# A change to a kernel

A Trainium2 kernel in Tile. Each change is traced through the code before it is run; then its result is given, and at the end why.

## The reference

~~~python
import jax, jax.numpy as jnp
from jax import lax
import numpy as np
D_MODEL = 1024
BATCH = 1
SEQ = 2048
DEPTH = 1
N_MIXERS = 2
N_MEM = 256
MIX_WIDTH = D_MODEL
MEM_HEADS = 4
MEM_WIDTH = MIX_WIDTH // 4
MEM_HEAD_DIM = MEM_WIDTH // MEM_HEADS
MAIN_WIDTH = MIX_WIDTH - MEM_WIDTH
MLA_HEADS = 12
QK_NOPE = 64
QK_ROPE = 32
V_HEAD = MAIN_WIDTH // MLA_HEADS
Q_LORA = (3 * D_MODEL) // 8
KV_LORA = D_MODEL // 4
ROPE_THETA = 10000.0
Q_BLOCK = 128
FNET_GROUPS = 4
FNET_GROUP_DIM = MAIN_WIDTH // FNET_GROUPS
EPS = 1e-6
MLA_IN = Q_LORA + KV_LORA + QK_ROPE + MEM_WIDTH + MIX_WIDTH
FNET_IN = MAIN_WIDTH + MEM_WIDTH + MIX_WIDTH
kernel_name = "hybrid_mla_fnet_memory_encoder"
def rmsnorm(x, g):
    xf = x.astype(jnp.float32)
    y = xf * lax.rsqrt(jnp.mean(xf * xf, axis=-1, keepdims=True) + EPS)
    return (y * g.astype(jnp.float32)).astype(x.dtype)
def rope_tables(positions):
    inv_freq = 1.0 / (ROPE_THETA ** (jnp.arange(0, QK_ROPE, 2, dtype=jnp.float32) / QK_ROPE))
    ang = positions.astype(jnp.float32)[..., None] * inv_freq
    return jnp.cos(ang), jnp.sin(ang)
def apply_rope(t, cos, sin):
    tf = t.astype(jnp.float32)
    t1, t2 = tf[..., : QK_ROPE // 2], tf[..., QK_ROPE // 2:]
    return jnp.concatenate([t1 * cos - t2 * sin, t2 * cos + t1 * sin], axis=-1).astype(t.dtype)
def mla_attention(q_nope, q_rope, k_nope, k_rope, v):
    B, S, H, _ = q_nope.shape
    nb = S // Q_BLOCK
    scale = 1.0 / float(np.sqrt(QK_NOPE + QK_ROPE))
    def to_blocks(t):
        return jnp.moveaxis(t.reshape((B, nb, Q_BLOCK) + t.shape[2:]), 1, 0)
    def one_block(args):
        qn, qr = args
        s = (jnp.einsum('bqhd,bkhd->bhqk', qn, k_nope)
             + jnp.einsum('bqhr,bkr->bhqk', qr, k_rope)).astype(jnp.float32) * scale
        p = jax.nn.softmax(s, axis=-1).astype(v.dtype)
        return jnp.einsum('bhqk,bkhd->bqhd', p, v)
    out = lax.map(one_block, (to_blocks(q_nope), to_blocks(q_rope)))
    return jnp.moveaxis(out, 0, 1).reshape(B, S, H * V_HEAD)
def memory_cross_attention(q_mem, mem, mem_norm_g, w_mem_kv):
    B, S, _ = q_mem.shape
    q = q_mem.reshape(B, S, MEM_HEADS, MEM_HEAD_DIM)
    kv = (rmsnorm(mem, mem_norm_g) @ w_mem_kv).reshape(B, mem.shape[1], 2, MEM_HEADS, MEM_HEAD_DIM)
    k, v = kv[:, :, 0], kv[:, :, 1]
    s = jnp.einsum('bshd,bmhd->bhsm', q, k).astype(jnp.float32) * (1.0 / float(np.sqrt(MEM_HEAD_DIM)))
    p = jax.nn.softmax(s, axis=-1).astype(v.dtype)
    return jnp.einsum('bhsm,bmhd->bshd', p, v).reshape(B, S, MEM_WIDTH)
def mla_layer(x, mem, cos, sin, norm_g, w_in, q_norm_g, kv_norm_g, w_uq, w_ukv,
              mem_norm_g, w_mem_kv, w_out):
    B, S, _ = x.shape
    h = rmsnorm(x, norm_g)
    proj = h @ w_in
    o1 = Q_LORA
    o2 = o1 + KV_LORA
    o3 = o2 + QK_ROPE
    o4 = o3 + MEM_WIDTH
    c_q, c_kv, k_rope = proj[..., :o1], proj[..., o1:o2], proj[..., o2:o3]
    q_mem, gate = proj[..., o3:o4], proj[..., o4:]
    q = (rmsnorm(c_q, q_norm_g) @ w_uq).reshape(B, S, MLA_HEADS, QK_NOPE + QK_ROPE)
    kv = (rmsnorm(c_kv, kv_norm_g) @ w_ukv).reshape(B, S, MLA_HEADS, QK_NOPE + V_HEAD)
    q_nope = q[..., :QK_NOPE]
    q_rope = apply_rope(q[..., QK_NOPE:], cos[:, :, None, :], sin[:, :, None, :])
    k_nope, v = kv[..., :QK_NOPE], kv[..., QK_NOPE:]
    k_rope = apply_rope(k_rope, cos, sin)
    attn = mla_attention(q_nope, q_rope, k_nope, k_rope, v)
    mem_out = memory_cross_attention(q_mem, mem, mem_norm_g, w_mem_kv)
    branch = jnp.concatenate([attn, mem_out], axis=-1) * jax.nn.silu(gate)
    return x + branch @ w_out
def fnet_layer(x, mem, norm_g, w_in, w_fnet, mem_norm_g, w_mem_kv, w_out):
    B, S, _ = x.shape
    h = rmsnorm(x, norm_g)
    proj = h @ w_in
    f = proj[..., :MAIN_WIDTH].reshape(B, S, FNET_GROUPS, FNET_GROUP_DIM).astype(jnp.float32)
    q_mem = proj[..., MAIN_WIDTH:MAIN_WIDTH + MEM_WIDTH]
    gate = proj[..., MAIN_WIDTH + MEM_WIDTH:]
    spec = jnp.fft.fft2(f, axes=(1, 3), norm='ortho').real
    mixed = jnp.einsum('bsgc,gcd->bsgd', spec, w_fnet.astype(jnp.float32))
    mixed = mixed.reshape(B, S, MAIN_WIDTH).astype(x.dtype)
    mem_out = memory_cross_attention(q_mem, mem, mem_norm_g, w_mem_kv)
    branch = jnp.concatenate([mixed, mem_out], axis=-1) * jax.nn.silu(gate)
    return x + branch @ w_out
def setup_inputs(seed: int = 0) -> dict:
    key = jax.random.key(seed)
    ks = jax.random.split(key, 24)
    f32 = jnp.float32
    def w(k, shape, fan_in):
        return jax.random.normal(k, shape, f32) * (fan_in ** -0.5)
    def gain(k, n):
        return 1.0 + 0.02 * jax.random.normal(k, (n,), f32)
    x = jax.random.normal(ks[0], (BATCH, SEQ, D_MODEL), f32)
    mem = jax.random.normal(ks[1], (BATCH, N_MEM, D_MODEL), f32)
    offsets = jax.random.randint(ks[2], (BATCH, 1), 0, 1024, dtype=jnp.int32)
    positions = (jnp.arange(SEQ, dtype=jnp.int32)[None, :] + offsets).astype(jnp.int32)
    return {
        "x": x,
        "mem": mem,
        "positions": positions,
        "norm_g_l0": gain(ks[3], D_MODEL),
        "w_in_l0": w(ks[4], (D_MODEL, MLA_IN), D_MODEL),
        "q_norm_g_l0": gain(ks[5], Q_LORA),
        "kv_norm_g_l0": gain(ks[6], KV_LORA),
        "w_uq_l0": w(ks[7], (Q_LORA, MLA_HEADS * (QK_NOPE + QK_ROPE)), Q_LORA),
        "w_ukv_l0": w(ks[8], (KV_LORA, MLA_HEADS * (QK_NOPE + V_HEAD)), KV_LORA),
        "mem_norm_g_l0": gain(ks[9], D_MODEL),
        "w_mem_kv_l0": w(ks[10], (D_MODEL, 2 * MEM_WIDTH), D_MODEL),
        "w_out_l0": w(ks[11], (MIX_WIDTH, D_MODEL), MIX_WIDTH),
        "norm_g_l1": gain(ks[12], D_MODEL),
        "w_in_l1": w(ks[13], (D_MODEL, FNET_IN), D_MODEL),
        "w_fnet_l1": w(ks[14], (FNET_GROUPS, FNET_GROUP_DIM, FNET_GROUP_DIM), FNET_GROUP_DIM),
        "mem_norm_g_l1": gain(ks[15], D_MODEL),
        "w_mem_kv_l1": w(ks[16], (D_MODEL, 2 * MEM_WIDTH), D_MODEL),
        "w_out_l1": w(ks[17], (MIX_WIDTH, D_MODEL), MIX_WIDTH),
        "final_norm_g": gain(ks[18], D_MODEL),
    }
def reference(x, mem, positions,
              norm_g_l0, w_in_l0, q_norm_g_l0, kv_norm_g_l0, w_uq_l0, w_ukv_l0,
              mem_norm_g_l0, w_mem_kv_l0, w_out_l0,
              norm_g_l1, w_in_l1, w_fnet_l1, mem_norm_g_l1, w_mem_kv_l1, w_out_l1,
              final_norm_g):
    cos, sin = rope_tables(positions)
    for i in range(DEPTH):
        if i % N_MIXERS == 0:
            x = mla_layer(x, mem, cos, sin, norm_g_l0, w_in_l0, q_norm_g_l0, kv_norm_g_l0,
                          w_uq_l0, w_ukv_l0, mem_norm_g_l0, w_mem_kv_l0, w_out_l0)
        else:
            x = fnet_layer(x, mem, norm_g_l1, w_in_l1, w_fnet_l1,
                           mem_norm_g_l1, w_mem_kv_l1, w_out_l1)
    return rmsnorm(x, final_norm_g)
_drawn_inputs = setup_inputs
def setup_inputs(seed=0):
    import zlib
    import numpy as np
    out = dict(_drawn_inputs(seed))
    spreads = {}
    factors = {'norm_g_l0': 8.0,
     'q_norm_g_l0': 8.0,
     'kv_norm_g_l0': 8.0,
     'mem_norm_g_l0': 8.0,
     'final_norm_g': 2.903}
    for name, (base, spread) in spreads.items():
        noise = np.random.default_rng([zlib.crc32(name.encode()), seed]).standard_normal(out[name].shape)
        drawn = base * np.exp(spread * noise) if base else spread * noise
        out[name] = __import__('jax').numpy.asarray(drawn.astype(out[name].dtype))
    for name, factor in factors.items():
        out[name] = (out[name] * factor).astype(out[name].dtype)
    return out
~~~

## The kernel

This version passes the check below. Parts that the changes do not touch are left out, as marked.

~~~python
from contextlib import ExitStack
import concourse.bass as bass
import concourse.tile as tile
from concourse import mybir
from concourse.masks import make_identity
from concourse._compat import with_exitstack
F16 = mybir.dt.float16
F32 = mybir.dt.float32
BF16 = mybir.dt.bfloat16
I32 = mybir.dt.int32
AF = mybir.ActivationFunctionType
ALU = mybir.AluOpType
AX = mybir.AxisListType
PSUM = bass.MemoryType.PSUM
P = 128
SEQ = 2048
# ... lines 17 to 22 left out
NOPE = 64
ROPE = 32
QKD = NOPE + ROPE
VD = 64
# ... lines 27 to 31 left out
NA = QL + ROPE
NB = KVL + QMEM
NPT = NT // 2
GATE = 1024
EPS = 1e-6
CH = 512
NCH = SEQ // CH
TPC = CH // P
WS = 64.0
IWS = 1.0 / WS
# ... lines 42 to 54 stand in the diff
MROW = 64.0
INV_FREQ = [1.0, 0.5623413324356079, 0.3162277638912201, 0.17782793939113617,
            0.10000000149011612, 0.05623412877321243, 0.03162277862429619, 0.017782794311642647,
            0.009999999776482582, 0.005623413249850273, 0.003162277862429619, 0.0017782794311642647,
            0.0010000000474974513, 0.000562341301701963, 0.0003162277862429619, 0.00017782794020604342]
PI = 3.141592653589793
TWO_PI_PARTS = [6.28125, 0.0019354820251464844, -1.7484555314695172e-07]
MAGIC = 12582912.0
@with_exitstack
def kernel_body(ctx: ExitStack, tc: tile.TileContext, a, out: bass.AP):
# ... lines 65 to 69 left out
    sb = ctx.enter_context(tc.tile_pool(name="sb", bufs=1))
    ps = ctx.enter_context(tc.tile_pool(name="ps", bufs=1, space=PSUM))
    pin = [False]
    class Ordered:
        def __init__(self, eng):
            self.eng = eng
        def __getattr__(self, name):
            f = getattr(self.eng, name)
            def g(*args, **kw):
                ins = f(*args, **kw)
                if pin[0]:
                    tc.keep_in_program_order(ins)
                return ins
            return g
# ... lines 84 to 97 stand in the diff
        if strict[0]:
            tc.keep_in_program_order(ins)
        return ins
    def transpose(o, i):
        ins = nc.tensor.transpose(o, i, ident)
        if strict[0]:
            tc.keep_in_program_order(ins)
    def stt(o, i0, s, i1, op0, op1):
        vec.scalar_tensor_tensor(out=o, in0=i0, scalar=s, in1=i1, op0=op0, op1=op1)
    def tsc(o, i, s1, s2, op0, op1):
        vec.tensor_scalar(out=o, in0=i, scalar1=s1, scalar2=s2, op0=op0, op1=op1)
    def acopy(o, i, scale=1.0):
        act.activation(o, i, AF.Copy, scale=scale)
    def evac_hilo(hi, lo, p, scale=1.0):
        acopy(hi, p, scale)
        if scale == 1.0:
            vec.tensor_tensor(lo, p, hi, op=ALU.subtract)
        else:
            stt(lo, p, scale, hi, ALU.mult, ALU.subtract)
# ... lines 117 to 122 left out
    ident16 = sb.tile([P, P], F16, name="ident16")
    vec.tensor_copy(ident16, ident)
    mh = sb.tile([P, 4, QKD + 2], F16, name="mrow")
    gps.memset(mh, 0.0)
    def max_row(dim, mr, k):
        tsc(mh[:, :, dim], mr, 1.0 / MROW, k, ALU.mult, ALU.add)
        pr = PT("m")
        for n in range(4):
            mm(pr[0:dim + 1, n * P:(n + 1) * P], mh[:, n, 0:dim + 1], ident16, n == 0, n == 3)
# ... lines 132 to 134 left out
    cT = sb.tile([P, 10, SEQ], F16, name="cT")
# ... lines 136 to 139 left out
    def rsqrt(v, r, t):
# ... lines 141 to 143 left out
        else:
            vec.tensor_tensor(t, r, r, op=ALU.mult)
            vec.tensor_tensor(t, t, v, op=ALU.mult)
        tsc(t, t, -0.5, 1.5, ALU.mult, ALU.add)
        vec.tensor_tensor(r, r, t, op=ALU.mult)
    def rsqrt_on(eng, v, r, t):
        gps.tensor_tensor(r, v, mhalf[:, 0:v.shape[-1]], op=ALU.pow)
        eng.tensor_tensor(t, r, r, op=ALU.mult)
        eng.tensor_tensor(t, t, v, op=ALU.mult)
        eng.tensor_scalar(out=t, in0=t, scalar1=-0.5, scalar2=1.5, op0=ALU.mult, op1=ALU.add)
        eng.tensor_tensor(r, r, t, op=ALU.mult)
    def rms_rows(src, junk, n, scale=1.0):
        st = T("st", [P, 4], F32)
        act.activation(junk, src, AF.Square, scale=scale, accum_out=st[:, 0:1])
        tsc(st[:, 1:2], st[:, 0:1], 1.0 / n, EPS, ALU.mult, ALU.add)
        rsqrt(st[:, 1:2], st[:, 2:3], st[:, 3:4])
        return st[:, 2:3]
    def row_norm(xn):
        hT = T("B", [P, 2, NK, P], F16)
        r = rms_rows(xn, hT[:, 0].rearrange("p k t -> p (k t)").bitcast(BF16), DM)
        vec.tensor_scalar(out=xn, in0=xn, scalar1=r, scalar2=None, op0=ALU.mult)
        return hT
    def row_T(xn, hT, scale=1.0):
        for hf in range(2):
            pt = PT("m")
# ... lines 169 to 172 left out
            evac_hilo(hT[:, 0, hf * 4:hf * 4 + 4, :], hT[:, 1, hf * 4:hf * 4 + 4, :], p3, scale)
    def split_w(hi, lo, src, s=WS):
        acopy(hi, src, s)
        stt(lo, src, s, hi, ALU.mult, ALU.subtract)
    def rope(t1, t2, c, s, pa, pb, pc):
        gps.tensor_tensor(pa, t1, c, op=ALU.mult)
        gps.tensor_tensor(pb, t2, s, op=ALU.mult)
        gps.tensor_tensor(pc, t1, s, op=ALU.mult)
        gps.tensor_tensor(t1, pa, pb, op=ALU.subtract)
        gps.tensor_tensor(pa, t2, c, op=ALU.mult)
        gps.tensor_tensor(t2, pa, pc, op=ALU.add)
# ... lines 184 to 187 left out
    def load_xT(t, cs=slice(0, DM)):
        if t not in raws:
            raws[t] = T("B", [P, DM], F32)
        load(raws[t][:, cs], a["xT"][t][:, cs])
    def load_w1(k):
        W1r[k] = T("B", [P, NW1], F32)
# ... lines 194 to 204 left out
    vec.tensor_scalar(out=gcol, in0=gcol, scalar1=WS, scalar2=None, op0=ALU.mult)
    rt = sb.tile([P, NT, 3], F32, name="rt")
    def stats(t):
        xs = T("V", [P, DM], F32)
        load(xs, x[t * P:(t + 1) * P, :])
        st = T("st", [P, 4], F32)
        act.activation(xs, xs, AF.Square, accum_out=st[:, 0:1])
        eng = vec if t < DVE_TO else gps
        eng.tensor_scalar(out=st[:, 1:2], in0=st[:, 0:1], scalar1=1.0 / DM, scalar2=EPS, op0=ALU.mult, op1=ALU.add)
        rsqrt_on(eng, st[:, 1:2], st[:, 2:3], st[:, 3:4])
        eng.tensor_scalar(out=rt[:, t, 0:1], in0=st[:, 2:3], scalar1=XW, scalar2=None, op0=ALU.mult)
# ... lines 216 to 226 left out
        vec.tensor_scalar(out=kf, in0=kf, scalar1=-MAGIC, scalar2=None, op0=ALU.add)
# ... lines 228 to 237 left out
        eng.tensor_tensor(dst[1], src, dst[0], op=ALU.subtract)
# ... lines 239 to 243 left out
    def x_steps(i):
# ... lines 245 to 251 left out
        def first():
# ... lines 253 to 275 left out
    def prod_mm(ps_, i, an, wn, start, stop, blk, cols=None, js=range(4), fill=None):
# ... lines 277 to 292 left out
    A = {}
# ... lines 294 to 345 left out
    def a_tile(c, j):
        if (c, j) not in A:
            A[(c, j)] = T("B", [P, TPC, 256], F32)
        return A[(c, j)]
# ... lines 350 to 353 left out
    rows = {}
    krT = [None]
    krn = [None]
    def post_norm(t, p, n, o, g):
        eng = vec if t < DVE_TO else gps
        st = T("st", [P, 4], F32)
        junk = rows[t][:, NA + KVL:NA + KVL + QL // 2].bitcast(BF16)
        act.activation(junk[:, 0:n], p, AF.Square, scale=rt[:, t, 0:1], accum_out=st[:, 0:1])
        eng.tensor_scalar(out=st[:, 1:2], in0=st[:, 0:1], scalar1=1.0 / n, scalar2=EPS, op0=ALU.mult, op1=ALU.add)
        rsqrt_on(eng, st[:, 1:2], st[:, 2:3], st[:, 3:4])
        eng.tensor_scalar(out=st[:, 2:3], in0=st[:, 2:3], scalar1=rt[:, t, 0:1], scalar2=None, op0=ALU.mult)
# ... lines 365 to 377 left out
    def post_b(t):
# ... lines 379 to 392 left out
        jobs = [(cT[:, :, t * P:(t + 1) * P], n.rearrange("p j c -> p (j c)"))]
        if i == TPC - 1:
            c = t // TPC
            jobs += [(krT[hl][:, c * CH:(c + 1) * CH].rearrange("p (j c) -> p j c", j=TPC),
                      krn[0][:, hl].rearrange("p j c -> p (j c)")) for hl in range(2)]
        late.append((point[0] + 6, jobs))
    late = []
    def post_c():
        while late and late[0][0] <= point[0]:
            for o, i in late.pop(0)[1]:
# ... lines 403 to 407 left out
    def load_mem(m):
        memT[m] = T("B", [P, DM], F32)
# ... lines 410 to 416 left out
    def load_wmem(j):
        wf = T("V", [P, 2, 2 * QMEM], F32)
        load(wf, a["w_mem_kv_l0"][j * 256:(j + 1) * 256, :].rearrange("(k p) c -> p k c", p=P))
        wt = wms[j] = T("B", [P, 2, 2, 2 * QMEM], F16)
# ... lines 421 to 425 left out
    def mem_acc(h, q):
        if h == 0 and q == 0:
            kmem[0] = T("V", [P, 2, 2, 2, NMEM], F16)
            gps.memset(kmem[0][NOPE:NOPE + 1, :, :, 1, :], -MROW)
            vmem[0] = T("cn", [P, 2, MHEADS, 2 * VD + 1], F16)
            gps.memset(vmem[0][:, :, :, 2 * VD:2 * VD + 1], 1.0 / BS)
        if q == 0:
            wms["p"] = (PT("pv"), PT("pv"))
        pp = wms["p"]
        for k in range(q * 4, q * 4 + 4):
            for m in range(2):
                mT = memT[m]
                for i in range(2):
# ... lines 439 to 450 left out
                    for n, (l, r) in enumerate(terms):
                        mm(o, l, r, st and n == 0, k == NK - 1 and n == 2)
        if q == 1:
            for i in range(2):
# ... lines 455 to 460 left out
                else:
                    p3 = pp[i][:, 0:QMEM].rearrange("p (h d) -> p h d", h=MHEADS)
                    evac_hilo(vmem[0][:, i, :, VD:2 * VD], vmem[0][:, i, :, 0:VD], p3, IWS)
    class Group:
        pass
    def max_steps(g):
        steps = []
        nkb = max(1, g.nkeys // 512)
        w = min(512, g.nkeys)
        g.mcol = None
        def part(qt, kb):
            def f():
                if g.mcol is None:
                    g.mcol = T("st", [P, TPC, nkb], F32)
                pm = PT("m")
                mm(pm[:, 0:w], g.qhi[0:g.kd, qt * P:(qt + 1) * P], g.khi(kb * w, w), True, True)
                vec.tensor_reduce(g.mcol[:, qt, kb:kb + 1], pm[:, 0:w], axis=AX.X, op=ALU.max)
            return f
        def fin():
            mr = T("st", [P, TPC], F32)
            if nkb > 1:
                vec.tensor_reduce(mr, g.mcol, axis=AX.X, op=ALU.max)
            else:
                vec.tensor_copy(mr, g.mcol.rearrange("p a b -> p (a b)"))
            acopy(g.qhi[g.dim:g.dim + 1, :], max_row(g.dim, mr, -LN16 / (g.scale * MROW)))
        for qt in range(TPC):
            for kb in range(nkb):
                steps.append(part(qt, kb))
# ... lines 489 to 518 stand in the diff
        for qt in range(TPC):
            b = qt * PVW
            o = g.pv[:, b:b + PVW]
            hi, lo = phl[:, 0, qt * P:(qt + 1) * P], phl[:, 1, qt * P:(qt + 1) * P]
# ... lines 523 to 528 stand in the diff
        o3 = g.pv[:, 0:TPC * PVW].rearrange("p (q w) -> p q w", q=TPC)
        rc = T("st", [P, TPC, 1], F32)
# ... lines 531 to 548 stand in the diff
            while self.pending:
                self.pop()
    stream = Stream()
    mtile = []
    mtag = ["pv"]
    def mem_steps(t):
        st = {}
        W = 2 * VD + 1
        def qm():
            q = st["q"] = T("W1", [P, MHEADS, 2, P], F16)
            pt = PT("m")
            for i in range(2):
                transpose(pt[:, i * P:(i + 1) * P], qrow(t)[:, i * P:(i + 1) * P])
            for j in range(2):
                src = pt[j * 64:(j + 1) * 64, 0:2 * P].rearrange("p (i t) -> p i t", i=2)
                acopy(q[0:NOPE, j::2, :, :], src.unsqueeze(2).to_broadcast([NOPE, 2, 2, P]))
                vec.tensor_tensor(q[NOPE:P, j::2, 0, :], src, q[0:NOPE, j::2, 0, :], op=ALU.subtract)
        def kt(h, n, o, w):
            return kmem[0][0:NOPE + 1 if n else P, h // 2, h % 2, n, o:o + w]
        def mx():
            mc = T("st", [P, MHEADS], F32)
            for i in range(2):
                pm = PT("m")
                for j in range(2):
                    h = 2 * i + j
                    mm(pm[:, j * NMEM:(j + 1) * NMEM], st["q"][:, h, 0, :], kt(h, 0, 0, NMEM), j == 0, True)
                vec.tensor_reduce(mc[:, 2 * i:2 * i + 2], pm.rearrange("p (j k) -> p j k", j=2),
                                        axis=AX.X, op=ALU.max)
            st["mc"] = mc
        def fin():
            pr = max_row(NOPE, st["mc"], -LN16 / (SC_MEM * MROW))
            acopy(st["q"][NOPE:NOPE + 1, :, 1, :], pr.rearrange("p (h t) -> p h t", h=MHEADS))
        def sc():
            q = st["q"]
            if not mtile:
                mtile.append(T("V", [P, 2, 2, CH], F16))
            for u in range(2):
                s = PT(mtag[0])
                for h in range(MHEADS):
                    o = s[:, h * P:(h + 1) * P]
                    mm(o, kt(h, 0, u * P, P), q[:, h, 0, :], h == 0, False)
                    mm(o, kt(h, 1, u * P, P), q[0:NOPE + 1, h, 1, :], False, True)
                ph = mtile[0][:, u]
                act.activation(ph[:, 0, :], s, AF.Exp, scale=SC_MEM)
                act.activation(s, s, AF.Exp, scale=SC_MEM)
                vec.tensor_tensor(ph[:, 1, :], s, ph[:, 0, :], op=ALU.subtract)
        def pvs():
            o = PT(mtag[0])
            for h in range(MHEADS):
                b = h * PVW
                for u in range(2):
                    hi, lo = [mtile[0][:, u, n, h * P:(h + 1) * P] for n in range(2)]
                    vl, vh = vmem[0][:, u, h, 0:VD], vmem[0][:, u, h, VD:W]
                    mm(o[:, b:b + PVW], hi, vh, u == 0 and h == 0, False)
                    mm(o[:, b:b + VD], hi, vl, False, False)
                    mm(o[:, b:b + PVW], lo, vh, False, u == 1)
            o3 = o[:, 0:MHEADS * PVW].rearrange("p (q w) -> p q w", q=MHEADS)
            rc = T("st", [P, MHEADS, 1], F32)
            vec.reciprocal(rc, o3[:, :, VD:PVW])
# ... lines 608 to 621 stand in the diff
    qst = []
    Wp = {}
    Ws = {}
    def load_wp(p):
        su = T("cn", [P, 3, 2 * QKD], F32)
        nc.sync.dma_start(su, a["wuq"][p].rearrange("(k p) c -> p k c", p=P))
        sk = T("cn", [P, 2, 2 * P], F32)
        nc.sync.dma_start(sk, a["wukv"][p].rearrange("(k p) c -> p k c", p=P))
        Ws[p] = (su, sk)
    def prep_w(p):
        if p not in Ws:
            load_wp(p)
        su, sk = Ws.pop(p)
        wu = T("W1", [P, 2, 3, 2 * QKD], F16)
        split_w(wu[:, 0], wu[:, 1], su)
        wk = T("W1", [P, 2, 2, 2 * P], F16)
        split_w(wk[:, 0], wk[:, 1], sk)
# ... lines 639 to 646 stand in the diff
        for hd in range(2):
            for new, old in zip(Kt[p][hd], krT):
                if new is not old:
                    nc.sync.dma_start(new[NOPE:QKD, :], old[NOPE:QKD, :])
        krT[:] = Kt[p][0]
    def alloc_v(p):
        Vt[p] = [T("V", [P, NT, 2 * VD + 1], F16) for _ in range(2)]
        for hd in range(2):
            gps.memset(Vt[p][hd][:, :, 2 * VD:2 * VD + 1], 1.0 / BS)
    def prep_k(p, c):
        wk = Wp[p][1]
        pk = PT("m")
        sl = slice(c * CH, (c + 1) * CH)
        for k in range(2):
            whi = wk[:, 0, k, 0:P]
            wlo = wk[:, 1, k, 0:P]
            mm(pk, wlo, ckvT[:, 0, k, sl], k == 0, False)
            mm(pk, whi, ckvT[:, 1, k, sl], False, False)
            mm(pk, whi, ckvT[:, 0, k, sl], False, k == 1)
        for hd in range(2):
            hi, lo = Kt[p][hd]
            evac_hilo(hi[0:NOPE, sl], lo[0:NOPE, sl], pk[hd * 64:(hd + 1) * 64, :], IWS)
    def prep_v(p, c):
        wk = Wp[p][1]
        pk = PT("m")
        for i in range(4):
            t = c * 4 + i
            ts_ = slice(t * P, (t + 1) * P)
            for k in range(2):
# ... lines 676 to 678 left out
                mm(o, ckvT[:, 1, k, ts_], vhi, k == 0 and i == 0, False)
                mm(o, ckvT[:, 0, k, ts_], vlo, False, False)
                mm(o, ckvT[:, 0, k, ts_], vhi, False, k == 1)
        p4 = pk.rearrange("p (i h d) -> p i h d", i=4, h=2)
        for hd in range(2):
            v = Vt[p][hd]
            evac_hilo(v[:, c * 4:c * 4 + 4, VD:2 * VD], v[:, c * 4:c * 4 + 4, 0:VD], p4[:, :, hd, :], IWS)
    def prep_q_steps(p, c):
        hold = {}
        sl = slice(c * CH, (c + 1) * CH)
        NP = 2 * NOPE
        RP = 2 * ROPE
        def rope_nat():
            wu = Wp[p][0]
            pq = PT("m")
            for i in range(TPC):
                ts_ = slice((c * TPC + i) * P, (c * TPC + i + 1) * P)
                o = pq[:, i * RP:(i + 1) * RP]
                for k in range(3):
                    mm(o, cqT[:, 1, k, ts_], wu[:, 0, k, NP:], k == 0 and i == 0, False)
                    mm(o, cqT[:, 0, k, ts_], wu[:, 1, k, NP:], False, False)
                    mm(o, cqT[:, 0, k, ts_], wu[:, 0, k, NP:], False, k == 2)
            W = TPC * RP
            qn = T("cn", [P, W + 3 * P], F32)
            acopy(qn[:, 0:W], pq[:, 0:W], IWS)
            q4 = qn[:, 0:W].rearrange("p (t h d) -> p t h d", t=TPC, h=2)
            pa, pb, pc = [qn[:, W + n * P:W + (n + 1) * P].rearrange("p (t h f) -> p t h f", t=TPC, h=2)
                          for n in range(3)]
            t0 = c * TPC
            cs = ctab[:, t0:t0 + TPC, :].unsqueeze(2).to_broadcast([P, TPC, 2, 16])
            sn = stab[:, t0:t0 + TPC, :].unsqueeze(2).to_broadcast([P, TPC, 2, 16])
            rope(q4[:, :, :, 0:16], q4[:, :, :, 16:32], cs, sn, pa, pb, pc)
            if not qst:
                qst.append(T("B", [P, 2, 2, TPC, P], F16))
# ... lines 713 to 715 left out
            hi, lo = [n[:, :, hl, :, NOPE:QKD] for hl in range(2)]
            acopy(hi, qh)
            gps.tensor_tensor(lo, qh, hi, op=ALU.subtract)
            for hd in range(2):
                qt = Qt[(p, hd, c)] = T("W1", [P, 2, CH], F16)
                nc.sync.dma_start(qt.rearrange("p a (i c) -> p (a i) c", i=TPC),
                                  n[:, hd].rearrange("p a i c -> p (a i c)"), transpose=True)
        def nope():
            wu = Wp[p][0]
            pq = PT("m")
            for k in range(3):
                mm(pq, wu[:, 1, k, 0:NP], cqT[:, 0, k, sl], k == 0, False)
                mm(pq, wu[:, 0, k, 0:NP], cqT[:, 1, k, sl], False, False)
                mm(pq, wu[:, 0, k, 0:NP], cqT[:, 0, k, sl], False, k == 2)
            for hd in range(2):
                qt = Qt[(p, hd, c)]
                evac_hilo(qt[0:NOPE, 0, :], qt[0:NOPE, 1, :], pq[hd * NOPE:(hd + 1) * NOPE, :], IWS)
        return [rope_nat, nope]
    def mla_group(p, hd, c):
        g = Group()
        g.kd = QKD
        g.c, g.col = c, (p * 2 + hd) * VD
        g.nkeys, g.dim, g.scale = SEQ, QKD, SC_MLA
        hi, lo = Kt[p][hd]
        g.khi = lambda o, n, e=0: hi[0:QKD + e, o:o + n]
        g.klo = lambda o, n: lo[0:QKD, o:o + n]
        qt = Qt[(p, hd, c)]
        g.qhi, g.qlo = qt[:, 0, :], qt[:, 1, :]
# ... lines 744 to 751 stand in the diff
    point = [0]
    def fill():
        point[0] += 1
        post_c()
        if hq and (hq[0][0] <= point[0] or not fq):
            hq.pop(0)[1]()
        elif fq:
            f = fq.pop(0)
            if f is not None:
                f()
    Wg = {}
    wgt, wgr, wgs = {}, {}, {}
    scr = {"b": dram.tile([P, 4, 3, 2, 512], F16, name="scr_b")}
    def wg_load(j):
        r = wgr[j] = [T("B", [P, GATE], F32) for _ in range(2)]
        for b in range(2):
            load(r[b], w_in[(j + 4 * b) * P:(j + 4 * b + 1) * P, NW1:NW1 + GATE])
    def wg_put(name, j, dst, src, eng):
        Wg[(name, j)] = hilo((dst[:, 0], dst[:, 1]), src, eng)
    def wg_base(j, n):
        g = gcol[:, j + 4 * (n > 0):j + 4 * (n > 0) + 1]
        d = T("W1", [P, 2, 512], F16)
        split_w(d[:, 0], d[:, 1], wgr[j][n > 0][:, (n // 2) * 512:(n // 2 + 1) * 512], g)
        nc.sync.dma_start(scr["b"][:, j, n], d)
    def wg_sum(j, n):
# ... lines 777 to 779 left out
        if n == 0:
            gps.tensor_tensor(b11, b12, b11, op=ALU.subtract)
            acopy(b22, b22, gg)
            stt(b12, b12, g, b22, ALU.mult, ALU.subtract)
        elif n == 1:
            stt(b22, b11, g, b22, ALU.mult, ALU.subtract)
            wgt[j] = T("B", [P, 2, 2, 512], F16)
            wg_put("T2", j, wgt[j][:, 0], b22, gps)
        elif n == 2:
            d = wgt[j][:, 1]
            acopy(d[:, 0], b11, g)
            stt(d[:, 1], b11, g, d[:, 0], ALU.mult, ALU.subtract)
            Wg[("T1", j)] = (d[:, 0], d[:, 1])
        elif n == 3:
            wgs[j] = T("B", [P, 2, 2, 512], F16)
            wg_put("T3", j, wgs[j][:, 0], b12, gps)
        else:
            stt(b21, b21, gg, b22, ALU.mult, ALU.add)
            wg_put("T4", j, wgs[j][:, 1], b21, vec)
            wgr.pop(j)
    def wg_reload():
        for j in range(4):
            d = T("B", [P, 2, 2, 512], F16)
            nc.sync.dma_start(d, scr["b"][:, j, 0:2])
            for n, b in enumerate(("B11", "B21")):
                Wg[(b, j)] = (d[:, n, 0], d[:, n, 1])
        for j in range(0, 4, 2):
            d = T("B", [P, 2, 2, 512], F16)
# ... lines 808 to 812 left out
    def silu(src, t, h):
        tmp = T("B", [P, 2, 512], F32)
        th, e = tmp[:, 0], tmp[:, 1]
        act.activation(th, src, AF.Tanh, scale=rt[:, t, 1:2])
        act.activation(e, src, AF.Relu, scale=rt[:, t, 2:3])
        act.activation(th, th, AF.Abs)
        act.activation(e, e, AF.Exp, scale=-1.0)
        stt(e, src, rt[:, t, 1:2], e, ALU.mult, ALU.mult)
        for q in range(2):
            qs = slice(q * 256, (q + 1) * 256)
            o = a_row(t, 2 * h + q)
            if 2 * h + q < 3:
                stt(o, th[:, qs], 1.0, e[:, qs], ALU.add, ALU.mult)
            else:
                stt(e[:, qs], th[:, qs], 1.0, e[:, qs], ALU.add, ALU.mult)
                gps.tensor_tensor(o, o, e[:, qs], op=ALU.mult)
    def add(o, i0, i1):
        vec.tensor_tensor(o, i0, i1, op=ALU.add)
    def gate_pair(i, after={}):
        t0, t1 = 2 * i, 2 * i + 1
        X, Y, Z = PT("sc"), PT("sc"), PT("sc")
        num = [0]
        def run(ps_, an, wn, st, sp):
            prod_mm(ps_, i, an, wn, st, sp, wg, fill=fill)
# ... lines 837 to 839 left out
        q1, u2, u3 = [T("cn", [P, 512], F32) for _ in range(3)]
        if i:
            run(X, "A11", "B11", True, False)
            acopy(q1, X)
            run(Y, "S2", "T2", True, False)
            add(u2, Y, q1)
            run(Z, "S1", "T1", True, False)
            run(Y, "S3", "T3", False, False)
            add(u3, Y, q1)
            add(u3, u3, Z)
        else:
# ... lines 851 to 855 left out
            add(u3, u3, Z)
            run(X, "A11", "B11", True, False)
            acopy(q1, X)
            add(u3, u3, q1)
            add(u2, u2, q1)
        silu(u3, t1, 1)
        run(X, "A12", "B21", False, True)
        silu(X, t0, 0)
        run(Y, "A22", "T4", False, True)
        add(q1, q1, Y)
        silu(q1, t1, 0)
        run(Z, "S4", "B22", False, True)
        add(u2, u2, Z)
        silu(u2, t0, 1)
# ... lines 870 to 886 stand in the diff
        tr = [lambda m=m: mem_T(m) for m in range(2)]
        acc = [lambda h=h, q=q: mem_acc(h, q) for h in range(2) for q in range(2)]
        for f in (n[0], w[0], None, n[1], w[1], None, w[2], tr[0], w[3], tr[1], None, *acc):
            fq.extend([f, None])
    MEM_OFF = (0, 3, 7, 11, 14)
    mwave = {}
    for t in range(NT):
        for n in range(5):
            mwave[5 * t + MEM_OFF[n]] = (t, n)
    mwave = [mwave.get(n) for n in range(5 * NT + 16)]
    mst = {}
    def mem_upto(t):
        while mwave and (mwave[0] is None or mwave[0][0] <= t):
            w = mwave.pop(0)
            if w is None:
                if t == NT - 1:
                    fq.append(None)
                continue
            u, n = w
            fq.append(lambda u=u, n=n: mst.setdefault(u, mem_steps(u) if u not in mst else None)[n]())
# ... lines 907 to 915 left out
    for j in range(4):
        wq.append(lambda j=j: wg_load(j))
        wq.extend([lambda j=j, n=n: wg_base(j, n) for n in range(3)])
        wq.extend([lambda j=j, n=n: wg_sum(j, n) for n in range(5)])
    side = {}
    def fill1a(p):
        point[0] += 1
        post_c()
        for f in side.pop(p, ()):
            f()
        if p in (0, 1, 2, 3, 5, 6, 7) and fq and side["t"] > 2:
            f = fq.pop(0)
            if f is not None:
                f()
        if p in WG_AT and wq and side["t"] > 4:
            wq.pop(0)()
    mem_prep()
    for t in range(NT):
        strict[0] = t > 1
        pp = pps.get(t)
        if pp is None:
            side = {"t": t}
            add_ = lambda p, f: side.setdefault(p, []).append(f)
# ... lines 939 to 958 left out
            pp = [PT("sc"), None]
            gemm1a(pp, t, 0)
            post_a0(t, pp[0])
            pp[1] = PT("sc")
# ... lines 963 to 975 left out
    hq.append((point[0] + 4, lambda: post_b(NT - 1)))
    mem_upto(NT - 1)
    fq[:] = [f for g in fq for f in (g, *[None] * FQN)]
    wg_reload()
    for i, c in ((1, 0.5), (2, -1.0)):
        vec.tensor_scalar(out=rt[:, :, i:i + 1], in0=rt[:, :, 0:1], scalar1=c, scalar2=None, op0=ALU.mult)
    x_load(1)
    for i in range(NPT):
# ... lines 984 to 999 left out
        if i + 1 < NPT:
            for n, f in zip(X_AT, x_steps(i + 1)):
                hooks.setdefault(n, []).append(f)
        if i + 2 < NPT:
            hooks.setdefault(X_AT[2], []).append(lambda: x_load(i + 2))
# ... lines 1005 to 1007 left out
    while hq or fq:
# ... lines 1009 to 1011 left out
    def branch_T(i):
# ... lines 1013 to 1015 left out
        eng = gps if early else vec
        (a11, a12), (a21, a22) = [[[a_row(2 * i + t, 2 * h + q) for q in range(2)] for h in range(2)] for t in range(2)]
        def comb(out, x0, x1, op):
            for q in range(2):
                eng.tensor_tensor(out[q], x0[q], x1[q], op=op)
            return out
        def put(name, src, eng):
            n = T("V", [P, 2, H], F16)
            for q, r in enumerate(src):
                hilo((n[:, 0, q * 256:(q + 1) * 256], n[:, 1, q * 256:(q + 1) * 256]), r, eng)
            d = T("B" if name in ("A11", "A12") and not early else "W1", [P, 8, P], F16)
# ... lines 1027 to 1029 left out
        return [
            lambda: put("A11", a11, eng),
            lambda: put("A22", a22, eng),
            lambda: put("S1", comb(a22, a21, a22, ALU.add), gps),
            lambda: put("S3", comb(a21, a11, a21, ALU.subtract), gps),
            lambda: put("S2", comb(a11, a22, a11, ALU.subtract), gps),
            lambda: put("A12", a12, eng),
            lambda: put("S4", comb(a12, a12, a11, ALU.subtract), gps),
        ]
    order = [(p, hd, c) for p in range(NPAIR) for c in range(NCH) for hd in range(2)]
    cur = first["g"]
    wo_in = a["w_out_l0"]
    wot = {}
    wo_scr = dram.tile([7, P, 4, 2, 512], F16, name="wo_scr")
# ... lines 1044 to 1046 left out
    def wo_load(i):
        j, n = i // 2, i % 2
        r = raw[i] = T("B", [P, 2, 2, 256], F32)
# ... lines 1050 to 1052 left out
    def wo_split(i, b0, names):
        j, n = i // 2, i % 2
        st = {}
        def hi(b):
            def f():
                if "s" not in st:
                    st["s"] = T("B", [P, 2, 2, 256], F16)
                pool(gps.tensor_copy(st["s"][:, 0, b], raw[i][:, b0, b]))
            return f
        def lo(b):
            def f():
                s = st["s"]
                pool(gps.tensor_tensor(s[:, 1, b], raw[i][:, b0, b], s[:, 0, b], op=ALU.subtract))
# ... lines 1066 to 1068 left out
    def wo_steps(i):
# ... lines 1070 to 1072 left out
        def diff(n):
# ... lines 1074 to 1076 left out
            pool(gps.tensor_tensor(o, x0, x1, op=ALU.subtract))
# ... lines 1078 to 1081 left out
    def wo_get(name):
        b = WO_BLK.index(name)
        if b < 2:
            w = [T("B", [P, 2, 2, 512], F16) for _ in range(2)]
            parts = [w[k // 2][:, k % 2] for k in range(4)]
        else:
            o = 2 + 2 * b if b < 4 else 2 * b - 8
            c4 = cT[:, o:o + 2].rearrange("p b (k h c) -> p (b k) h c", k=2, h=2)
            parts = [c4[:, k] for k in range(4)]
        for k in range(4):
            nc.sync.dma_start(parts[k], wo_scr[b, :, k])
        wot[name] = parts
    def wo(name, k, hl):
# ... lines 1095 to 1103 stand in the diff
    for n, f in enumerate(branch_T(0)):
        wo_at.setdefault(BR_AT[0] + (BR_AT[1] + n * BR_AT[2]) // 16, []).append(((BR_AT[1] + n * BR_AT[2]) % 16, f))
    def wo_slots(gi):
        return wo_at.get(gi, ())
    for gi, (p, hd, c) in enumerate(order):
        slots = [[] for _ in range(16)]
        j = gi % 8
        if hd == 0:
            np_, nc_ = (p, c + 1) if c < NCH - 1 else (p + 1, 0)
            if p == NPAIR - 1 and c:
                np_, nc_ = p, c + 2
        if hd == 0 or gi == len(order) - 7:
            if hd:
                np_, nc_ = p, 2
            if np_ < NPAIR and nc_ < NCH:
                st = prep_q_steps(np_, nc_)
                for u, s in zip((2,11), st):
                    slots[u].append(s)
        if p + 1 < NPAIR:
            if j == 0:
                slots[8].append(lambda p=p: prep_w(p + 1))
                slots[12].append(lambda p=p: (alloc_k(p + 1), alloc_v(p + 1)))
            if j in (1, 3):
                for n, u in ((0, 3), (1, 11)):
                    slots[u].append(lambda p=p, cc=(j // 2) * 2 + n: prep_k(p + 1, cc))
            if j in (5, 7):
                for n, u in ((0, 3), (1, 11)):
                    slots[u].append(lambda p=p, cc=((j - 4) // 2) * 2 + n: prep_v(p + 1, cc))
        for u, f in wo_slots(gi):
            slots[u].append(f)
        if gi + 1 < len(order):
            hold = {}
            def mk(n, key):
                def f():
                    if "g" not in hold:
                        hold["g"] = mla_group(*key)
                        hold["s"] = max_steps(hold["g"])
                    hold["s"][n]()
                return f
            for n in range(16):
                slots[(n * 13) // 16 if True else n].append(mk(n, order[gi + 1]))
            slots[14].append(mk(16, order[gi + 1]))
        for u in range(16):
            stream.unit(cur, u)
            if gi >= WO_FIRST and ucount[0] % 8 in (1, 4, 7) and wo_todo:
                wo_todo.pop(0)()
# ... lines 1150 to 1153 left out
    stream.flush()
    SC = IWS / BS
    chain = [None]
    def prod(ps_, i, an, wn, start, stop, cols=None):
        args = (ps_, i, an, wn, start, stop, wo, cols)
        if chain[0] is None or start:
# ... lines 1160 to 1165 left out
    L, R = slice(0, 512), slice(512, DM)
# ... lines 1167 to 1170 left out
    for i in range(NT // 2):
# ... lines 1172 to 1174 left out
        y0, y1 = T("B", [P, DM], F32), T("B", [P, DM], F32)
        nc.sync.dma_start(y0, x[t0 * P:(t0 + 1) * P, :])
        nc.sync.dma_start(y1, x[t1 * P:(t1 + 1) * P, :])
        e0, e1 = T("B", [P, DM], F32), T("B", [P, DM], F32)
        p1, u2, u3 = e0[:, L], e0[:, R], e1[:, L]
        X, Y, Z = PT("pv" if i else "sc"), PT("sc"), PT("sc")
        prod(X, i, "A11", "B11", True, False)
        acopy(p1, X, SC)
        gps.tensor_tensor(y1[:, L], y1[:, L], p1, op=ALU.add)
        prod(Y, i, "S2", "T2", True, False)
        stt(u2, Y, SC, p1, ALU.mult, ALU.add)
        gps.tensor_tensor(y0[:, R], y0[:, R], u2, op=ALU.add)
        prod(Z, i, "S1", "T1", True, last)
        stt(y1[:, R], Z, SC, y1[:, R], ALU.mult, ALU.add)
        if last:
            stt(y0[:, R], Z, SC, y0[:, R], ALU.mult, ALU.add)
        for an in ("S3", "A12") if last else ("A12", "S3"):
            if an == "A12":
                prod(X, i, "A12", "B21", False, True)
                stt(y0[:, L], X, SC, y0[:, L], ALU.mult, ALU.add)
# ... lines 1195 to 1200 stand in the diff
                gps.tensor_tensor(y1[:, R], y1[:, R], u3, op=ALU.add)
        if not last:
            prod(Z, i, "S4", "B22", False, True)
            stt(y0[:, R], Z, SC, y0[:, R], ALU.mult, ALU.add)
            finish(t0, y0, e0)
        prod(Y, i, "A22", "T4", False, True)
        stt(y1[:, L], Y, SC, y1[:, L], ALU.mult, ALU.add)
        if not last:
            finish(t1, y1, e1)
    i, t0, t1 = NT // 2 - 1, NT - 2, NT - 1
    yg = T("B", [P, DM], F32)
# ... lines 1212 to 1214 left out
    def rstd(n0, n1):
        st = T("st", [P, 4], F32)
        vec.tensor_reduce(st[:, 0:1], sq[:, n0:n1], axis=AX.X, op=ALU.add)
        tsc(st[:, 1:2], st[:, 0:1], 1.0 / DM, EPS, ALU.mult, ALU.add)
# ... lines 1219 to 1228 left out
    for n in range(2):
        cs = slice(n * 256, (n + 1) * 256)
        ys = slice(512 + n * 256, 512 + (n + 1) * 256)
        Z = PT("pv" if n else "sc")
        prod(Z, i, "S4", "B22", True, True, cs)
        stt(y0[:, ys], Z[:, cs], SC, y0[:, ys], ALU.mult, ALU.add)
        square(y0, e0, ys, n + 1)
        vec.tensor_tensor(yg[:, ys], y0[:, ys], gf[:, ys], op=ALU.mult)
    r0 = rstd(0, 3)
    vec.tensor_scalar(out=yg[:, L], in0=yg[:, L], scalar1=r0, scalar2=None, op0=ALU.mult)
# ... lines 1239 to 1242 left out
def kernel(**inputs):
# ... lines 1244 to 1249 left out
    def put(name, a):
        a = _np.ascontiguousarray(a)
        arrays[f"in_{name}_dram"] = a
        aps[name] = nc.dram_tensor(f"in_{name}_dram", a.shape, mybir.dt.from_np(a.dtype),
                                   kind="ExternalInput").ap()
# ... lines 1255 to 1258 left out
    put("w1", _np.concatenate([w[:, 0:QL], w[:, QL + KVL:QL + KVL + ROPE], w[:, QL:QL + KVL],
                               w[:, QL + KVL + ROPE:NW1]], axis=1))
    put("xT", x.reshape(NT, P, NK, P).transpose(0, 3, 2, 1).reshape(NT, P, DM))
    put("gcols", _np.concatenate([_np.asarray(inputs[n]).reshape(NK, P).T
                                  for n in ("norm_g_l0", "mem_norm_g_l0")], axis=1))
    wuq = _np.asarray(inputs["w_uq_l0"]).reshape(QL, NPAIR, 2, QKD)
    put("wuq", _np.concatenate([wuq[..., :NOPE].reshape(QL, NPAIR, 2 * NOPE),
                                wuq[..., NOPE:].reshape(QL, NPAIR, 2 * ROPE)], axis=2).transpose(1, 0, 2))
    put("wukv", _np.asarray(inputs["w_ukv_l0"]).reshape(KVL, NPAIR, 2, 2, VD).transpose(1, 0, 3, 2, 4)
        .reshape(NPAIR, KVL, 4 * VD))
    put("posT", _np.asarray(inputs["positions"])[0].reshape(NT, P).T)
    put("inv_freq", _np.array(INV_FREQ, dtype=_np.float32))
    out = nc.dram_tensor("out_0_dram", (1, SEQ, DM), F32, kind="ExternalOutput").ap()
# ... lines 1272 to 1275 left out
~~~

## The check

Each version is built for the chip and then run in the instruction-level simulator with its race detector on. The run must end, and the outputs must be finite and agree with the reference within bounds. A version can fail by a data race, a semaphore race, a deadlock, NaN or inf, wrong values, a read of memory that it has not written, or a refusal by the build. The simulator fills memory that was never written with NaN and refuses most reads of bytes that still belong to an earlier tile. Tile gives a tile its slot at its first write; tiles of one tag take their slots in the order in which the code first writes them, while other ready work may be reordered; a deadlock over slots is found when the kernel is built.

## Change 1, to the kernel above

~~~diff
--- before.py
+++ after.py
@@ -42,13 +42,16 @@
 XS = 16.0
 XW = 1.0 / (XS * WS)
 BS = 1.0 / 16.0
+LAG = 3
+LAG_ROWS = 9
+P_HALVES = {"n": 10, "f": 4, "t": 8}
+P_GPS = (0, 2, 4, 6)
 PVW = VD + 1
 X_PART = {0: ((0, slice(0, 256)),), 1: ((0, slice(256, 1024)),), 2: ((1, slice(0, 512)),), 3: ((1, slice(512, 1024)),)}
 X_JOIN = 2
 DVE_TO = 4
 WO_FIRST = 2
 BR_AT = (46, 2, 2)
-A_AT = (0, 8, 24, 41)
 LN16 = 2.772588722239781
 SC_MLA = 1.0 / float(96.0 ** 0.5)
 SC_MEM = 1.0 / 8.0
@@ -84,14 +87,14 @@
     vec, act, gps = Ordered(nc.vector), Ordered(nc.scalar), Ordered(nc.gpsimd)
     dram = ctx.enter_context(tc.tile_pool(name="dram", bufs=1, space=bass.MemoryType.DRAM))
     TAGS = {"B": 29, "V": 4, "W1": 9, "cn": 4, "st": 4, "sm": 2,
-            "sc": 3, "m": 3, "pv": 2}
+            "x": 8}
     cnt = [0]
     def T(tag, shape, dt):
         cnt[0] += 1
         return sb.tile(shape, dt, tag=tag, bufs=TAGS[tag], name=f"{tag}_{cnt[0]}")
     def PT(tag):
         cnt[0] += 1
-        return ps.tile([P, 512], F32, tag=tag, bufs=TAGS[tag], name=f"ps_{tag}_{cnt[0]}")
+        return ps.tile([P, 512], F32, tag="x", bufs=TAGS["x"], name=f"ps_{tag}_{cnt[0]}")
     strict = [False]
     def mm(o, lhsT, rhs, start, stop):
         ins = nc.tensor.matmul(o, lhsT, rhs, start=start, stop=stop, skip_group_check=True)
@@ -489,30 +492,30 @@
         steps.append(fin)
         return steps
     ucount = [0]
+    def split_p(phl, pf):
+        eng = gps if ucount[0] % 8 in P_GPS else vec
+        ucount[0] += 1
+        eng.tensor_tensor(phl[:, 1, :], pf, phl[:, 0, :], op=ALU.subtract)
     def scores(g, u):
-        s = PT(g.sctag)
+        s = PT("sc")
         kl = g.klo(u * P, P)
         kh = g.khi(u * P, P)
         kh1 = g.khi(u * P, P, g.dim + 1 - g.kd)
         mm(s, kl, g.qhi[0:g.kd, :], True, False)
         mm(s, kh, g.qlo[0:g.kd, :], False, False)
         mm(s, kh1, g.qhi[0:g.dim + 1, :], False, True)
-        phl, pf = g.alloc()
-        if pf is None:
-            pf = s
+        phl, pf = p_half("n"), p_half("f")
         cast = g.last and u % 2 == 0
         if not cast:
             act.activation(phl[:, 0, :], s, AF.Exp, scale=g.scale)
         act.activation(pf, s, AF.Exp, scale=g.scale)
         if cast:
             vec.tensor_copy(phl[:, 0, :], pf)
-        eng = gps if ucount[0] % 8 in (0, 3, 6) else vec
-        ucount[0] += 1
-        eng.tensor_tensor(phl[:, 1, :], pf, phl[:, 0, :], op=ALU.subtract)
+        split_p(phl, pf)
         g.p[u] = phl
     def pv(g, u):
         if u == 0:
-            g.pv = PT(g.pvtag)
+            g.pv = PT("pv")
         phl = g.p.pop(u)
         last = u == g.nkeys // P - 1
         vl, vh = g.v(u)
@@ -523,6 +526,41 @@
             mm(o, hi, vh, u == 0 and qt == 0, False)
             mm(g.pv[:, b:b + VD], hi, vl, False, False)
             mm(o, lo, vh, False, last)
+    def scores_rows(g, u):
+        qt, kb = divmod(u, NCH)
+        q = slice(qt * P, (qt + 1) * P)
+        s = PT("sc")
+        kl, kh = g.klo(kb * CH, CH), g.khi(kb * CH, CH)
+        mm(s, g.qhi[0:g.kd, q], kl, True, False)
+        mm(s, g.qlo[0:g.kd, q], kh, False, False)
+        mm(s, g.qhi[0:g.kd, q], kh, False, True)
+        if kb == 0:
+            g.banks, g.mcol = [], T("st", [P, NCH], F32)
+        vec.tensor_reduce(g.mcol[:, kb:kb + 1], s, axis=AX.X, op=ALU.max)
+        g.banks.append(s)
+        if kb < NCH - 1:
+            return
+        nb = T("st", [P, 2], F32)
+        vec.tensor_reduce(nb[:, 0:1], g.mcol, axis=AX.X, op=ALU.max)
+        tsc(nb[:, 1:2], nb[:, 0:1], -g.scale, LN16, ALU.mult, ALU.add)
+        for k, s in enumerate(g.banks):
+            phl, pf, tr = p_half("n"), p_half("f"), p_half("t")
+            act.activation(phl[:, 0, :], s, AF.Exp, scale=g.scale, bias=nb[:, 1:2])
+            act.activation(pf, s, AF.Exp, scale=g.scale, bias=nb[:, 1:2])
+            split_p(phl, pf)
+            nc.sync.dma_start(tr, phl.rearrange("p a c -> p (a c)"), transpose=True)
+            g.p[qt * NCH + k] = tr
+    def pv_rows(g, u):
+        if u == 0:
+            g.pv = PT("pv")
+        tr = g.p.pop(u)
+        qt, kb = divmod(u, NCH)
+        o = g.pv[:, qt * PVW:(qt + 1) * PVW]
+        for j in range(TPC):
+            vl, vh = g.v(kb * TPC + j)
+            mm(o, tr[:, j], vh, u == 0 and j == 0, False)
+            mm(o[:, 0:VD], tr[:, j], vl, False, False)
+            mm(o, tr[:, TPC + j], vh, False, kb == NCH - 1 and j == TPC - 1)
     def evac(g):
         at = a_tile(g.c, g.col // 256)
         gs = at[:, :, g.col % 256:g.col % 256 + VD]
@@ -531,18 +569,20 @@
         vec.reciprocal(rc, o3[:, :, VD:PVW])
         vec.tensor_tensor(gs, o3[:, :, 0:VD], gs, op=ALU.mult)
         gps.tensor_tensor(gs, gs, rc.to_broadcast([P, TPC, VD]), op=ALU.mult)
-    LAG = 3
     class Stream:
         def __init__(self):
             self.pending = []
+            self.n = 0
         def unit(self, g, u):
-            scores(g, u)
-            self.pending.append((g, u))
-            if len(self.pending) > LAG:
+            (scores_rows if g.rows else scores)(g, u)
+            self.pending.append((self.n + (LAG_ROWS if g.rows else LAG), self.n, g, u))
+            self.n += 1
+            self.pending.sort(key=lambda e: e[:2])
+            while self.pending and self.pending[0][0] < self.n:
                 self.pop()
         def pop(self):
-            g, u = self.pending.pop(0)
-            pv(g, u)
+            _, _, g, u = self.pending.pop(0)
+            (pv_rows if g.rows else pv)(g, u)
             if u == g.nkeys // P - 1:
                 evac(g)
         def flush(self):
@@ -608,14 +648,20 @@
             vec.tensor_tensor(qrow(t).rearrange("p (q w) -> p q w", q=MHEADS), o3[:, :, 0:VD],
                               rc.to_broadcast([P, MHEADS, VD]), op=ALU.mult)
         return [qm, mx, fin, sc, pvs]
-    upool = []
-    uidx = [0]
-    def mla_alloc():
-        if not upool:
-            upool.extend(T("B", [P, 1024], F32) for _ in range(4))
-        tl = upool[uidx[0] % 4]
-        uidx[0] += 1
-        return tl[:, 0:512].bitcast(F16).rearrange("p (a b) -> p a b", a=2), tl[:, 512:1024]
+    halves = {}
+    hidx = {"n": 0, "f": 0, "t": 0}
+    def p_half(kind):
+        if kind not in halves:
+            h = halves[kind] = []
+            for _ in range(P_HALVES[kind] // 2):
+                if kind == "f":
+                    tl = T("B", [P, 2, CH], F32)
+                else:
+                    tl = T("B", [P, 2, 2, CH] if kind == "n" else [P, 2, 8, P], F16)
+                h.extend((tl[:, 0], tl[:, 1]))
+        n = hidx[kind]
+        hidx[kind] = n + 1
+        return halves[kind][n % P_HALVES[kind]]
     Kt = {}
     Vt = {}
     Qt = {}
@@ -639,8 +685,7 @@
         Wp[p] = (wu, wk)
     def alloc_k(p):
         Kt[p] = [[T("B", [P, SEQ], F16) for _ in range(2)] if p or hd else list(krT) for hd in range(2)]
-        for hd in range(2):
-            gps.memset(Kt[p][hd][0][QKD:QKD + 1, :], -MROW)
+        gps.memset(Kt[p][1][0][QKD:QKD + 1, :], -MROW)
         if p:
             copy_kr(p)
     def copy_kr(p):
@@ -744,8 +789,7 @@
         g.v = lambda u: (Vt[p][hd][:, u, 0:VD], Vt[p][hd][:, u, VD:2 * VD + 1])
         g.p = {}
         g.last = (p, hd, c) == (NPAIR - 1, 1, NCH - 1)
-        g.pvtag, g.sctag = "pv", "sc"
-        g.alloc = mla_alloc
+        g.rows = hd == 0
         return g
     krT[:] = [T("B", [P, SEQ], F16), T("B", [P, SEQ], F16)]
     fq, hq = [], []
@@ -870,17 +914,18 @@
     FQN = 2
     X_AT = (0, 1, 2)
     WG_AT = (1, 2, 3, 5, 7)
-    spill = dram.tile([NCH, 3, P, TPC, 256], F32, name="spill")
+    spill = dram.tile([NCH, 4, P, TPC, 256], F32, name="spill")
     def spill_A(c):
         for j in (1, 2, 3):
-            nc.sync.dma_start(spill[c, j - 1], A.pop((c, j)))
+            put_A(j, c)
+    def put_A(j, c):
+        nc.sync.dma_start(spill[c, j], A.pop((c, j)))
     def reload_A(j, c):
-        nc.sync.dma_start(a_tile(c, j), spill[c, j - 1])
+        nc.sync.dma_start(a_tile(c, j), spill[c, j])
     first = {}
     def first_max():
         gps.memset(mh, 0.0)
         first["g"] = mla_group(0, 0, 0)
-        fq.extend(max_steps(first["g"]))
     def mem_prep():
         w = [lambda j=j: load_wmem(j) for j in range(4)]
         n = [lambda m=m: mem_norm(m) for m in range(2)]
@@ -1095,9 +1140,12 @@
         return wot[name][k][:, hl]
     wo_at = {}
     wo_todo = [f for i in range(8) for f in wo_steps(i)]
-    for n in range(12):
-        c, j = n % NCH, 1 + n // NCH
-        wo_at.setdefault(A_AT[j] + c, []).append((0, lambda j=j, c=c: reload_A(j, c)))
+    for j, c in ((j, c) for j in range(2) for c in range(NCH)):
+        g = 16 * j + 2 * c
+        wo_at.setdefault(g + 11, []).append((0, lambda j=j, c=c: put_A(j, c)))
+        wo_at.setdefault(g + 15, []).append((1, lambda j=j, c=c: reload_A(j + 1, c)))
+    for n, j in enumerate((0, 1, 3)):
+        wo_at.setdefault(41 + n, []).append((0, lambda j=j: reload_A(j, 0)))
     for n, name in enumerate(WO_BLK):
         g = (41 if n < 4 else 46) + n % 2
         wo_at.setdefault(g, []).append((5, lambda name=name: wo_get(name)))
@@ -1195,6 +1243,9 @@
                 if not last:
                     for f in branch_T(i + 1):
                         f()
+                    if i % 2 == 0 and i < 6:
+                        for j in (0, 1, 3):
+                            reload_A(j, i // 2 + 1)
             else:
                 prod(Y, i, "S3", "T3", False, False)
                 stt(u3, Y, SC, p1, ALU.mult, ALU.add)
~~~

### Trace

1. The hunks in order.
 - Constants: `LAG = 3`, `LAG_ROWS = 9`, `P_HALVES = {"n": 10, "f": 4, "t": 8}` and `P_GPS` are added, and `A_AT` goes.
 - `TAGS`: PSUM tags sc/m/pv (3+3+2) become one tag `x` with 8 banks.
 - `scores` takes its probability buffers from `p_half`, and the subtraction moves into `split_p`.
 - New `scores_rows` and `pv_rows` work with queries on the partitions, four banks per query tile, a DMA transpose into `tr`, and `st` tiles.
 - `Stream` gets a counter, due times and a sort.
 - `p_half` replaces `mla_alloc`: 5+2+4 = 11 `B` tiles instead of 4.
 - `alloc_k` drops the -MROW row for head 0, and `g.rows = hd == 0`.
 - `spill` has four slabs, with `put_A` added. `first_max` no longer queues `max_steps`.
 - The `wo_at` reload times change, and the tail gains reloads inside `if not last`.

2. PSUM slots. Can more than 8 banks be live in program order? Before attention, each old tag was within its limit, so the sum was at most 3+3+2 = 8. In attention a row group holds up to 4 entries of `g.banks`. Row units n=0..15 are due at 9..24 and column units 16..31 at 19..34, so two `g.pv` banks overlap. `prep_*` and `max_steps` open one `PT("m")` and finish it. That makes 4+2+1 = 7, so this closes.

3. `st` slots (4). Live at a row unit 4qt+3 are `g.mcol` of the next group's `max_steps`, the row `g.mcol`, and `nb`, which is 3. `rc` and `mr` are used and dropped inside their own functions. This closes.

4. `B` slots (29). At a pair boundary the live tiles are K 4+4, `qst` 1, halves 11 and A 4, giving 24. That leaves 5 for `raw[i]` and `st["s"]`. One `raw` tile carries all four blocks of its slab, so a few tiles suffice on the printed lines; the prefetch depth lies in left-out lines. At gi 41 to 46: K 4, `qst` 1, halves 11, A 4+3, `wo_get` 4, which is 27. Tile sizes are 4096 bytes (`[P, 2, 2, CH]` F16, `[P, 2, CH]` F32, `[P, 2, 8, P]` F16), the same as `[P, DM]` F32. No cycle is seen.

5. Spill order. (c, 0) is last written by gi 9+2c, a column group whose final pop falls in gi 10+2c after unit 2. `put_A` runs at gi 11+2c. (c, 1) is reloaded at gi 15+2c, and its first evac is in gi 17+2c. For j=1 the same distances apply, 16 later. `branch_T(0)` runs at gi 46, after the reloads at 41, 42 and 43. In the tail, i=0 reloads c=1 and `branch_T(2)` at i=1 reads it; i=2 and i=4 likewise. Slab 3 is written by `spill_A`. This closes.

6. Is the removed -MROW row still read for head 0? Row groups use `g.khi(kb * CH, CH)` with e=0, so rows 0:96. `max_steps` is unchanged and still runs for the row groups prepared by `mk`; it also reads rows 0:`kd`. Group 0 lacks its max row, and `scores_rows` reads only `g.qhi[0:g.kd, q]`. This closes.

7. Operands. `split_p` on GpSimd reads `pf` and `phl`, both in SBUF, so the PSUM ban in the Trainium skill's PSUM page is kept. The transpose is F16, issued from sync into SBUF, [128, 1024] to [128, 8, 128], the same form as the existing `qt` transpose. `tr[:, j]` holds keys on the partitions for block kb*4+j, matching `g.v(kb * TPC + j)`. The bias -scale*max + LN16 matches the column form, whose product with -MROW gives -max + LN16/scale. `pv_rows` starts only at u=0, j=0, which clears the whole bank's bits; later query columns then overwrite first and add afterwards. These close.

8. Does the lag fit the halves? The "n" halves of a row unit are read at once by the transpose. Column halves live 3 units further, with 10 in rotation. At the column-to-row boundary, column units 29..31 are popped by n=34, before row unit 35 allocates its four. This closes. "f" is read at once by `split_p`.

9. "t" halves: 8 in rotation. Group 0 by hand.
 - Unit 3 takes indices 0..3, so `g.p[0..3]` are halves 0..3.
 - Unit 7 takes 4..7, so `g.p[4..7]` are halves 4..7.
 - Unit 11 takes 8..11, and `halves[kind][n % P_HALVES[kind]]` gives halves 0..3 again.
 Which units have been popped by then? An entry carries `self.n + LAG_ROWS` = k+9, and it is popped when `self.pending[0][0] < self.n`, with `self.n` already incremented. After unit 9, `self.n` = 10 and unit 0 (due 9) goes. After unit 10, `self.n` = 11 and unit 1 (due 10) goes. Unit 2 is due at 11 and 11 < 11 is false.

10. Unit 11 follows. `unit` calls `scores_rows` first, so the transposes of units 8..11 are written into halves 0..3 before any pop. Only then does `self.n` become 12 and `pv_rows(g, 2)` is issued; unit 3 follows after unit 12. Both read `tr` halves 2 and 3, which now hold units 10 and 11, that is query tile 2 with kb 2 and 3.

11. Can Tile's dependency tracking rescue it? It orders accesses as the program gives them: the second transpose is program-earlier than the matmul of unit 2, so the matmul waits for the new data. There is no race and no stale tile: the half belongs to one living `B` tile and is fully written. The result is simply another query tile's probabilities.

12. The second wrap. Unit 15 writes indices 12..15 into halves 4..7. After unit 14, `self.n` = 15, so units 0..5 are popped; 6 and 7 (due 15 and 16) are not. They read the data of units 14 and 15. Units 8..15 are popped before the next row group's unit 3 at n=35 (index 16), since the last is due at 24. Query tiles 2 and 3 are right; tiles 0 and 1 take the keys of kb=2 and 3 from tiles 2 and 3.

13. Size of the error. Each row group, so every even head and every chunk, has half its query tiles mixed with foreign weights over 1024 of 2048 keys. The weights are scaled by another row's max, and the ones column sums them too, so the values stay finite. The norm gains are multiplied by 8, so the attention is far from uniform and the error is large.

14. Forecast: slots, spill order, operands and start flags hold on the printed lines, with a small remainder for `B` pressure in left-out lines. The certain fault is the reuse of the "t" halves two units before their last readers. The run should end with finite outputs that disagree with the reference.

Verdict before the run: it gives wrong values (chance of passing: 4 in 100).

### Result

The version produced NaN or inf.

~~~text
NonfiniteError: st_699_5656 has 832 nonfinite elements, 2.5390625%
~~~

## Trying a fix

Steps 9 to 12 found it. 32768 is 128 × `TPC` × `VD`, likely `rc` broadcast in `evac`; 832 is 13 × 64, so 13 reciprocals of zero sums. Foreign blocks replaced a row's largest weights. `LAG_ROWS` must drain units 3 and 7 before units 11 and 15.

~~~diff
--- before.py
+++ after.py
@@ -44,5 +44,5 @@
 BS = 1.0 / 16.0
 LAG = 3
-LAG_ROWS = 9
+LAG_ROWS = 7
 P_HALVES = {"n": 10, "f": 4, "t": 8}
 P_GPS = (0, 2, 4, 6)
~~~

Unit 3 is now due at 10 and popped after unit 10; unit 7 goes after unit 14, so each wrap of the eight "t" halves follows its last reader. Every row keeps its own maximum, so its sum cannot vanish. No tile is added, and PV banks overlap only over units 19 to 22. The remaining risk is an error hidden by the nonfinite stop, or a slot cycle from the earlier PV. Chance of passing: 87 in 100.

The patched version passed the check.

The run confirms the shorter lag; it was not run on a chip. The patch cures the fault: units 2, 3, 6 and 7 are read before their halves are rewritten. It keeps the whole change except two units of lag, so the first reader follows its transpose by four units, not six. Seven is the largest lag that eight halves allow. `P_HALVES["t"]` at 12 would be another place, for two more `B` tiles, untested.

## Why change 1 failed

A rotating half may be taken again only after its last reader has been issued, since Tile orders accesses as the program gives them. The code's rotation sets this rule. Before the change `mla_alloc` took one of four tiles per unit, and `LAG = 3` consumed unit u at the end of unit u+3, just before unit u+4 reused its tile. A chip would compute the same wrong weights (not run).

The trace in hindsight. Steps 9 to 12 found the cause with correct counts. Step 13 went wrong: "The weights are scaled by another row's max, and the ones column sums them too, so the values stay finite." It assumed a nonzero sum. The max bounds the weights above, but only the row's own maximum key guarantees a positive denominator, and the overwrite can remove exactly that key.

The printed lines showed the danger: weights stored in F16, gains multiplied by 8.0 (a sharp softmax), a sum over one own half and one foreign half, and an unguarded `vec.reciprocal(rc, o3[:, :, VD:PVW])`. The step itself noted that attention is "far from uniform", yet did not ask about underflow. Step 14's "finite outputs" and the verdict of wrong values inherit the error.

The message gives only a tile, a count and a percentage. That the 832 elements come from 13 reciprocals of zero sums is inferred from the shapes; the reuse of the halves itself follows from the printed code, and the patched run bears it out.

To carry over. When a rotating buffer of softmax weights is overwritten before its reader, also check whether the sum can lose the row's own maximum. With a sharp softmax in F16 the denominator can be zero, and the first symptom can then be inf in the reciprocal rather than wrong finite values.
